# Start-of-block credits on the pacing semaphores of the attention, key-scoring and expert-gather stages, with their wait thresholds restated

A Trainium2 kernel in raw Bass, reviewed for correctness before it was run.

## The reference

~~~python
import jax
import jax.numpy as jnp
from jax import lax
import numpy as np
D_MODEL = 1024
BATCH = 1
SEQ = 512
DEPTH = 1
GRID_W = 64
CTX_LEN = 256
N_MOD = 6
EPS = 1e-6
SGU_WIDTH = 1024
SGU_GROUPS = 8
SGU_GROUP_DIM = SGU_WIDTH // SGU_GROUPS
CHUNK = 128
MLA_HEADS = 8
QK_NOPE = 128
QK_ROPE = 64
V_DIM = 128
Q_RANK = 256
KV_RANK = 128
ROPE_THETA = 10000.0
Q_BLOCK = 128
PEER_HEADS = 8
N_KEYS = 128
N_EXPERTS = N_KEYS * N_KEYS
PEER_QK = 256
PEER_HALF = PEER_QK // 2
TOPK_HALF = 16
PEER_TOPK = 16
PEER_BLOCK = 128
OFF_U = 0
OFF_V = OFF_U + SGU_WIDTH
OFF_Q = OFF_V + SGU_WIDTH
OFF_KV = OFF_Q + Q_RANK
OFF_KR = OFF_KV + KV_RANK
OFF_GA = OFF_KR + QK_ROPE
OFF_GB = OFF_GA + D_MODEL
IN_WIDTH = OFF_GB + D_MODEL
kernel_name = 'hybrid_sgu_mla_peer_dit_layer'
def rms_norm(x, g):
    xf = x.astype(jnp.float32)
    y = xf * lax.rsqrt(jnp.mean(xf * xf, axis=-1, keepdims=True) + EPS)
    return (y * g.astype(jnp.float32)).astype(x.dtype)
def modulate(h, shift, scale):
    return h * (1 + scale) + shift
def rope_1d(x, pos):
    quarter = x.shape[-1] // 2
    freqs = ROPE_THETA ** (-jnp.arange(quarter, dtype=jnp.float32) / quarter)
    ang = pos.astype(jnp.float32)[:, None] * freqs[None, :]
    shape = (x.shape[1],) + (1,) * (x.ndim - 3) + (quarter,)
    cos = jnp.cos(ang).reshape(shape).astype(x.dtype)
    sin = jnp.sin(ang).reshape(shape).astype(x.dtype)
    x1, x2 = x[..., :quarter], x[..., quarter:]
    return jnp.concatenate([x1 * cos - x2 * sin, x1 * sin + x2 * cos], axis=-1)
def axial_rope(x, rows, cols):
    half = x.shape[-1] // 2
    return jnp.concatenate([rope_1d(x[..., :half], rows), rope_1d(x[..., half:], cols)], axis=-1)
def mla_q(cq, g_q, w_uq):
    b, t, _ = cq.shape
    q = (rms_norm(cq, g_q) @ w_uq).reshape(b, t, MLA_HEADS, QK_NOPE + QK_ROPE)
    return q[..., :QK_NOPE], q[..., QK_NOPE:]
def mla_kv(ckv, g_kv, w_ukv):
    b, t, _ = ckv.shape
    kv = (rms_norm(ckv, g_kv) @ w_ukv).reshape(b, t, MLA_HEADS, QK_NOPE + V_DIM)
    return kv[..., :QK_NOPE], kv[..., QK_NOPE:]
def attend(qn, qr, kn, kr, v):
    b, t, h, _ = qn.shape
    nb = t // Q_BLOCK
    scale = (QK_NOPE + QK_ROPE) ** -0.5
    def block(args):
        qn_b, qr_b = args
        s = jnp.einsum('bqhd,bkhd->bhqk', qn_b, kn) + jnp.einsum('bqhr,bkr->bhqk', qr_b, kr)
        p = jax.nn.softmax(s.astype(jnp.float32) * scale, axis=-1).astype(v.dtype)
        return jnp.einsum('bhqk,bkhd->bqhd', p, v)
    qn_b = qn.reshape(b, nb, Q_BLOCK, h, QK_NOPE).swapaxes(0, 1)
    qr_b = qr.reshape(b, nb, Q_BLOCK, h, QK_ROPE).swapaxes(0, 1)
    o = lax.map(block, (qn_b, qr_b))
    return o.swapaxes(0, 1).reshape(b, t, h * V_DIM)
def chunk_sgu(u, v, g_sgu, w_s, b_s):
    b, t, _ = u.shape
    v = rms_norm(jax.nn.gelu(v), g_sgu).reshape(b, t // CHUNK, CHUNK, SGU_GROUPS, SGU_GROUP_DIM)
    sv = jnp.einsum('gpq,bnqgc->bnpgc', w_s, v) + b_s.T[:, :, None]
    return jax.nn.gelu(u) * sv.reshape(b, t, SGU_WIDTH)
def merge(o_a, o_b, g_a, g_b, w_pa, w_pb, w_o):
    return (jax.nn.sigmoid(g_a) * (o_a @ w_pa) + jax.nn.sigmoid(g_b) * (o_b @ w_pb)) @ w_o
def peer(h, w_pq, k1, k2, u_exp, v_exp):
    b, t, d = h.shape
    blocks = h.reshape(-1, PEER_BLOCK, d)
    def block(xb):
        q = (xb @ w_pq).reshape(PEER_BLOCK, PEER_HEADS, PEER_QK)
        s1 = jnp.einsum('thd,kd->thk', q[..., :PEER_HALF], k1).astype(jnp.float32)
        s2 = jnp.einsum('thd,kd->thk', q[..., PEER_HALF:], k2).astype(jnp.float32)
        s1t, i1 = lax.top_k(s1, TOPK_HALF)
        s2t, i2 = lax.top_k(s2, TOPK_HALF)
        n_cand = TOPK_HALF * TOPK_HALF
        cand = (s1t[..., :, None] + s2t[..., None, :]).reshape(PEER_BLOCK, PEER_HEADS, n_cand)
        cidx = (i1[..., :, None] * N_KEYS + i2[..., None, :]).reshape(PEER_BLOCK, PEER_HEADS, n_cand)
        top_s, pos = lax.top_k(cand, PEER_TOPK)
        idx = jnp.take_along_axis(cidx, pos, axis=-1)
        gw = jax.nn.softmax(top_s, axis=-1).astype(xb.dtype)
        act = jax.nn.gelu(jnp.einsum('thkd,td->thk', u_exp[idx], xb))
        return jnp.einsum('thk,thkd->td', gw * act, v_exp[idx])
    return lax.map(block, blocks).reshape(b, t, d)
def setup_inputs(seed: int = 0) -> dict:
    key = jax.random.key(seed)
    ks = jax.random.split(key, 26)
    L, D = DEPTH, D_MODEL
    def nrm(k, shape, scale):
        return jax.random.normal(k, shape, jnp.float32) * scale
    def gain(k, shape):
        return 1.0 + 0.05 * jax.random.normal(k, shape, jnp.float32)
    return {
        'x': nrm(ks[0], (BATCH, SEQ, D), 1.0),
        'c': nrm(ks[1], (BATCH, D), 1.0),
        'ctx': nrm(ks[2], (BATCH, CTX_LEN, D), 1.0),
        'c_ctx': nrm(ks[3], (D,), 1.0),
        'w_mod': nrm(ks[4], (L, D, N_MOD * D), 0.5 * D ** -0.5),
        'b_mod': nrm(ks[5], (L, N_MOD * D), 0.02),
        'g_pre1': gain(ks[6], (L, D)),
        'g_post1': gain(ks[7], (L, D)),
        'g_pre2': gain(ks[8], (L, D)),
        'g_post2': gain(ks[9], (L, D)),
        'w_in': nrm(ks[10], (L, D, IN_WIDTH), D ** -0.5),
        'g_q': gain(ks[11], (L, Q_RANK)),
        'g_kv': gain(ks[12], (L, KV_RANK)),
        'w_uq': nrm(ks[13], (L, Q_RANK, MLA_HEADS * (QK_NOPE + QK_ROPE)), Q_RANK ** -0.5),
        'w_ukv': nrm(ks[14], (L, KV_RANK, MLA_HEADS * (QK_NOPE + V_DIM)), KV_RANK ** -0.5),
        'g_sgu': gain(ks[15], (L, SGU_WIDTH)),
        'w_s': nrm(ks[16], (L, SGU_GROUPS, CHUNK, CHUNK), CHUNK ** -0.5),
        'b_s': nrm(ks[17], (L, SGU_GROUPS, CHUNK), 0.02),
        'w_pa': nrm(ks[18], (L, SGU_WIDTH, D), SGU_WIDTH ** -0.5),
        'w_pb': nrm(ks[19], (L, MLA_HEADS * V_DIM, D), (MLA_HEADS * V_DIM) ** -0.5),
        'w_o': nrm(ks[20], (L, D, D), D ** -0.5),
        'w_pq': nrm(ks[21], (L, D, PEER_HEADS * PEER_QK), D ** -0.5),
        'k1': nrm(ks[22], (L, N_KEYS, PEER_HALF), PEER_HALF ** -0.5),
        'k2': nrm(ks[23], (L, N_KEYS, PEER_HALF), PEER_HALF ** -0.5),
        'u_exp': nrm(ks[24], (L, N_EXPERTS, D), D ** -0.5),
        'v_exp': nrm(ks[25], (L, N_EXPERTS, D), D ** -0.5),
    }
def reference(x, c, ctx, c_ctx, w_mod, b_mod, g_pre1, g_post1, g_pre2, g_post2, w_in, g_q, g_kv,
              w_uq, w_ukv, g_sgu, w_s, b_s, w_pa, w_pb, w_o, w_pq, k1, k2, u_exp, v_exp):
    seq_len = x.shape[1]
    n_rows = seq_len // GRID_W
    rr, cc = jnp.meshgrid(jnp.arange(n_rows), jnp.arange(GRID_W), indexing='ij')
    rows, cols = rr.reshape(-1), cc.reshape(-1)
    for l in range(DEPTH):
        update_ctx = l < DEPTH - 1
        sh1x, sc1x, gt1x, sh2x, sc2x, gt2x = jnp.split(
            (jax.nn.silu(c) @ w_mod[l] + b_mod[l])[:, None, :], N_MOD, axis=-1)
        sh1c, sc1c, gt1c, sh2c, sc2c, gt2c = jnp.split(
            (jax.nn.silu(c_ctx) @ w_mod[l] + b_mod[l])[None, None, :], N_MOD, axis=-1)
        hx = modulate(rms_norm(x, g_pre1[l]), sh1x, sc1x)
        hc = modulate(rms_norm(ctx, g_pre1[l]), sh1c, sc1c)
        zx = hx @ w_in[l]
        zc_kv = hc @ w_in[l][:, OFF_KV:OFF_GA]
        kn_c, v_c = mla_kv(zc_kv[..., :KV_RANK], g_kv[l], w_ukv[l])
        kr_c = zc_kv[..., KV_RANK:]
        qn_x, qr_x = mla_q(zx[..., OFF_Q:OFF_KV], g_q[l], w_uq[l])
        qr_x = axial_rope(qr_x, rows, cols)
        kn_x, v_x = mla_kv(zx[..., OFF_KV:OFF_KR], g_kv[l], w_ukv[l])
        kr_x = axial_rope(zx[..., OFF_KR:OFF_GA], rows, cols)
        o_b = attend(qn_x, qr_x,
                     jnp.concatenate([kn_x, kn_c], axis=1),
                     jnp.concatenate([kr_x, kr_c], axis=1),
                     jnp.concatenate([v_x, v_c], axis=1))
        o_a = chunk_sgu(zx[..., OFF_U:OFF_V], zx[..., OFF_V:OFF_Q], g_sgu[l], w_s[l], b_s[l])
        y = merge(o_a, o_b, zx[..., OFF_GA:OFF_GB], zx[..., OFF_GB:], w_pa[l], w_pb[l], w_o[l])
        x = x + gt1x * rms_norm(y, g_post1[l])
        if update_ctx:
            zc = hc @ w_in[l][:, :OFF_KV]
            gc = hc @ w_in[l][:, OFF_GA:]
            qn_c, qr_c = mla_q(zc[..., OFF_Q:OFF_KV], g_q[l], w_uq[l])
            o_bc = attend(qn_c, qr_c, kn_c, kr_c, v_c)
            o_ac = chunk_sgu(zc[..., OFF_U:OFF_V], zc[..., OFF_V:OFF_Q], g_sgu[l], w_s[l], b_s[l])
            yc = merge(o_ac, o_bc, gc[..., :D_MODEL], gc[..., D_MODEL:], w_pa[l], w_pb[l], w_o[l])
            ctx = ctx + gt1c * rms_norm(yc, g_post1[l])
        hx2 = modulate(rms_norm(x, g_pre2[l]), sh2x, sc2x)
        x = x + gt2x * rms_norm(peer(hx2, w_pq[l], k1[l], k2[l], u_exp[l], v_exp[l]), g_post2[l])
        if update_ctx:
            hc2 = modulate(rms_norm(ctx, g_pre2[l]), sh2c, sc2c)
            ctx = ctx + gt2c * rms_norm(peer(hc2, w_pq[l], k1[l], k2[l], u_exp[l], v_exp[l]), g_post2[l])
    return x
_drawn_inputs = setup_inputs
def setup_inputs(seed=0):
    import zlib
    import numpy as np
    out = dict(_drawn_inputs(seed))
    spreads = {}
    factors = {'g_post2': 3.786, 'g_q': 3.999}
    for name, (base, spread) in spreads.items():
        noise = np.random.default_rng([zlib.crc32(name.encode()), seed]).standard_normal(out[name].shape)
        drawn = base * np.exp(spread * noise) if base else spread * noise
        out[name] = jnp.asarray(drawn.astype(out[name].dtype))
    for name, factor in factors.items():
        out[name] = (out[name] * factor).astype(out[name].dtype)
    return out
~~~

## The kernel before

This version passed the check below.

Parts that the change does not touch are left out, as marked.

~~~python
from contextlib import ExitStack, contextmanager
import numpy as np
import concourse.bass as bass
from concourse import mybir
F32 = mybir.dt.float32
U32 = mybir.dt.uint32
I32 = mybir.dt.int32
ACT = mybir.ActivationFunctionType
ALU = mybir.AluOpType
AX = mybir.AxisListType
P = 128
D = 1024
KD = D // P
SEQ = 512
CTX = 256
NT = SEQ // P
NC = CTX // P
KEYS = SEQ + CTX
NKT = KEYS // P
GRID_W = 64
EPS = 1e-6
GROUPS = 8
HEADS = 8
NOPE, ROPE, VD = 128, 64, 128
Q_RANK, KV_RANK = 256, 128
SCALE = (NOPE + ROPE) ** -0.5
OFF_U, OFF_V = 0, 1024
OFF_Q = 2048
OFF_GA = OFF_Q + Q_RANK + KV_RANK + ROPE
OFF_GB = OFF_GA + D
LATENT = Q_RANK + KV_RANK + ROPE
PH = 8
NK = 128
TOP = 16
SLOTS = PH * TOP
CH = 512
RING = 4
PI = 4
class Link:
    def __init__(self, eng, sem):
        self.eng, self.sem, self.n, self.base = eng, sem, 0, 0
    def __call__(self, ins, turn=None):
# ... lines 43 to 45 left out
        if turn is not None:
            self.eng.sem_inc(turn, 1)
    @contextmanager
    def loop(self, trips, per):
# ... lines 50 to 57 left out
def layer(nc, x, c, ctx_in, c_ctx, w_mod, b_mod, g_pre1, g_post1, g_pre2, g_post2, w_in, g_q, g_kv, w_uq, w_ukv,
# ... lines 59 to 66 left out
    FRONT = len(chunks)
    chunks += [(w_mod_k, s * CH, CH) for s in (6, 7, 8, 9, 4, 5, 10, 11)]
    MODS = len(chunks)
# ... lines 70 to 72 left out
    MERGE = len(chunks)
    chunks += [(w_pq_k, s * CH, CH) for s in range(4)]
    with ExitStack() as top:
        sems = {}
        def sem(name):
            if name not in sems:
                sems[name] = top.enter_context(nc.semaphore(name))
            return sems[name]
        def sb(name, shape, dtype=F32, scope=top):
            return scope.enter_context(nc.sbuf_tensor(name, shape, dtype))
# ... lines 83 to 91 left out
        PS = top.enter_context(nc.psum_tensor("PS", [P, 8, CH], F32))
# ... lines 93 to 111 left out
        with ExitStack() as here:
# ... lines 113 to 141 left out
            J_KR = 1 + 1 + KD + KD // 2 + NT + NC
            J_SGU = J_KR + 3 + 2 * NT + 2 + 4 + KD
            vec_in, x_in, ctx_in_s, tab_in = sem("vec_in"), sem("x_in"), sem("ctx_in"), sem("tab_in")
            full, read = sem("bank_full"), sem("bank_read")
            FULL, READ = full, read
# ... lines 147 to 151 left out
            @block.gpsimd
            def _(pool):
                nc.gpsimd.memset(ident[:, :], 0.0).then_inc(sem("ident_zero"), 1)
                nc.gpsimd.memset(eps[:, :], EPS).then_inc(sem("eps_set"), 1)
                pool.wait_ge(sem("ident_zero"), 1)
                nc.gpsimd.affine_select(out=ident[:, :], in_=ident[:, :], compare_op=ALU.not_equal, fill=1.0, base=0,
                                        pattern=[[-1, P]], channel_multiplier=1).then_inc(sem("ident_set"), 1)
                pool.wait_ge(w_load[4 % RING], 32)
                kr = w_ring[:, 4 % RING, :, Q_RANK + KV_RANK:LATENT]
                for twin in range(2):
# ... lines 162 to 277 left out
            def _(pe):
# ... lines 279 to 332 left out
                assert job == J_KR
                for kind, src, width in ((0, hT, SEQ), (1, hT, SEQ), (0, hcT, CTX)):
                    b = bank()
                    for k in range(KD):
                        last = nc.tensor.matmul(b[:, 0:width], krw[:, k, kind, :], src[:, k, :], start=k == 0, stop=k == KD - 1)
                    last.then_inc(full, 1)
                    job += 1
# ... lines 340 to 394 left out
        with ExitStack() as here:
# ... lines 396 to 410 left out
            neg_s = tmp("neg_s", [P, 2, 1])
            den = tmp("den", [P, 2, 1])
            rden = tmp("rden", [P, 2, 1])
            silu_rep = v_sb[:, 0:4, :, :].rearrange("p a b c -> p (a b c)").rearrange("p (k n) -> p k n", k=KD)
            bmod_rep = pT[:, 0:4, :].rearrange("p a n -> p (a n)").rearrange("p (g n) -> p g n", g=2)
            rep_in, pair_in, wqr_set = sem("rep_in"), sem("pair_in"), sem("wqr_set")
            proj_full, proj_read, rope_full, rope_done = sem("proj_full"), sem("proj_read"), sem("rope_full"), sem("rope_done")
            scores_full, max_done, exp_done, probs_done = sem("scores_full"), sem("max_done"), sem("exp_done"), sem("probs_done")
            pt_full, pt_copied, o_full, o_copied = sem("pt_full"), sem("pt_copied"), sem("o_full"), sem("o_copied")
            mod_full, mod_read = sem("mod_full"), sem("mod_read")
            PAIRS, PER = HEADS // 2, 2 * NT
            PROJ = 7
            block = here.enter_context(nc.Block())
            @block.sync
            def _(sp):
                sp.dma_start(cos_sb[:, :], rope_cos).then_inc(rep_in, 16)
                sp.dma_start(sin_sb[:, :], rope_sin).then_inc(rep_in, 16)
                for g, (seg, gain) in enumerate(((2, g_post1), (5, g_post2))):
                    sp.dma_start(gates[:, g, :], gain[0].partition_broadcast(P)).then_inc(rep_in, 16)
                    sp.dma_start(bmod_rep[:, g, :], b_mod[0][seg * D:(seg + 1) * D].partition_broadcast(P)).then_inc(rep_in, 16)
                def load_pair(h):
                    width = 2 * (NOPE + ROPE)
                    sp.dma_start(wq[:, :, :], w_uq[0].rearrange("(k p) n -> p k n", p=P)[:, :, bass.ds(h * width, width)]).then_inc(pair_in, 16)
                    width = 2 * (NOPE + VD)
                    sp.dma_start(wkv[:, :, :].rearrange("p h n -> p (h n)"), w_ukv[0][:, bass.ds(h * width, width)]).then_inc(pair_in, 16)
                load_pair(0)
                load_chunks(sp, FRONT + RING, MODS + RING - 1)
                sp.wait_ge(mod_full, 5)
                load(sp, MODS + RING - 1)
                with sp.Fori(1, PAIRS) as h:
                    sp.wait_ge(proj_full, h * PROJ)
                    load_pair(h)
            @block.tensor
            def _(pe):
                for s in range(4):
                    w = chunk(pe, FRONT + s)
                    for m in range(4):
                        for k in range(KD):
                            last = nc.tensor.matmul(PS[:, 0, 4 * s + m:4 * s + m + 1], w[:, k, m * P:(m + 1) * P], silu_c[:, 0, k:k + 1],
                                                    start=k == 0, stop=k == KD - 1)
                            if s and m == 0 and k == 0:
                                last.then_inc(w_used, 1)
                last.then_inc(mod_full, 1)
                pe.wait_ge(sem("rep_set"), 1)
                for s in range(4):
                    w = chunk(pe, FRONT + 4 + s)
                    for k in range(KD):
                        last = nc.tensor.matmul(PS[:, 1 + s, :], silu_rep[:, k, :], w[:, k, :], start=k == 0, stop=k == KD - 1)
                        if k == 0:
                            last.then_inc(w_used, 1)
                    last.then_inc(mod_full, 1)
                pe.wait_ge(mod_read, 5)
                with pe.Fori(0, PAIRS) as h:
                    pe.wait_ge(pair_in, h * 32 + 32)
                    pe.wait_ge(exp_done, h * PER)
                    pe.wait_ge(pt_copied, h * PER)
                    pe.wait_ge(o_copied, h * 2)
                    for i in range(2):
                        for k in range(2):
                            last = nc.tensor.matmul(PS[:, i, :], wq[:, k, i * (NOPE + ROPE):i * (NOPE + ROPE) + NOPE], cqT[:, k, :], start=k == 0, stop=k == 1)
                        last.then_inc(proj_full, 1)
                    pe.wait_ge(wqr_set, h * 6 + 6)
                    for kind in range(2):
                        for k in range(2):
                            last = nc.tensor.matmul(PS[:, 2 + kind, :], wqr[:, k, kind, :], cqT[:, k, :], start=k == 0, stop=k == 1)
                        last.then_inc(rope_full, 1)
                    for i in range(2):
                        nc.tensor.matmul(PS[:, 4 + 2 * i, :], wkv[:, i, 0:NOPE], ckvT[:, 0:SEQ], start=True, stop=True)
                        nc.tensor.matmul(PS[:, 5 + 2 * i, 0:CTX], wkv[:, i, 0:NOPE], ckvT[:, SEQ:KEYS], start=True, stop=True).then_inc(proj_full, 1)
                    for b in range(3):
                        if b < 2:
                            pe.wait_ge(proj_read, h * PROJ + b + 1)
                        else:
                            pe.wait_ge(rope_done, h + 1)
                        for t in range(2):
                            last = nc.tensor.matmul(PS[:, b, t * 2 * VD:(t + 1) * 2 * VD], ckvT[:, (2 * b + t) * P:(2 * b + t + 1) * P],
                                                    wkv[:, :, NOPE:NOPE + VD], start=True, stop=True)
                        last.then_inc(proj_full, 1)
                    def scores(n):
                        i, t, b = n // NT, n % NT, 2 * (n % 2)
                        r = slice(i * ROPE, (i + 1) * ROPE)
                        for bb, k0, k1 in ((b, 0, SEQ), (b + 1, SEQ, KEYS)):
                            nc.tensor.matmul(PS[:, bb, 0:k1 - k0], qnT[:, i, t * P:(t + 1) * P], knT[:, i, k0:k1], start=True, stop=False)
                            last = nc.tensor.matmul(PS[:, bb, 0:k1 - k0], qrT[r, t * P:(t + 1) * P], krT[r, k0:k1], start=False, stop=True)
                        last.then_inc(scores_full, 1)
                    pe.wait_ge(proj_read, h * PROJ + PROJ)
                    scores(0)
                    for n in range(PER):
                        if n + 1 < PER:
                            pe.wait_ge(exp_done, h * PER + n)
                            scores(n + 1)
                        pe.wait_ge(probs_done, h * PER + n + 1)
                        pe.wait_ge(pt_copied, h * PER + n)
                        for kt in range(NKT):
                            last = nc.tensor.transpose(PS[:, 4 + kt // 4, kt % 4 * P:(kt % 4 + 1) * P], probs[:, n % 2, kt * P:(kt + 1) * P], ident[:, :])
                        last.then_inc(pt_full, 1)
                        if n % NT == NT - 1:
                            i = n // NT
                            pe.wait_ge(pt_copied, h * PER + n + 1)
                            pe.wait_ge(o_copied, h * 2 + i)
                            for kt in range(NKT):
                                last = nc.tensor.matmul(PS[:, 6, :], v_sb[:, kt, i, :], pT[:, kt, :], start=kt == 0, stop=kt == NKT - 1)
                            last.then_inc(o_full, 1)
            @block.scalar
            def _(act):
                with act.Fori(0, PAIRS) as h:
                    act.wait_ge(pair_in, h * 32 + 32)
                    act.wait_ge(rope_full, h * 2)
                    for i in range(2):
                        src = wq[:, :, i * (NOPE + ROPE) + NOPE:(i + 1) * (NOPE + ROPE)]
                        nc.scalar.copy(wqr[:, :, 0, i * ROPE:(i + 1) * ROPE], src).then_inc(wqr_set, 1)
                        for part in range(2):
                            dst_v = wqr[:, :, 1, i * ROPE:(i + 1) * ROPE].rearrange("p k (h x q) -> p k h x q", h=2, x=2)[:, :, :, part, :]
                            src_v = src.rearrange("p k (h x q) -> p k h x q", h=2, x=2)[:, :, :, 1 - part, :]
                            nc.scalar.copy(dst_v, src_v).then_inc(wqr_set, 1)
                    job = 0
                    for dst, src in ((qnT[:, 0, :], PS[:, 0, :]), (qnT[:, 1, :], PS[:, 1, :]),
                                     (knT[:, 0, :], PS[:, 4:6, :].rearrange("p b n -> p (b n)")[:, 0:KEYS]),
                                     (knT[:, 1, :], PS[:, 6:8, :].rearrange("p b n -> p (b n)")[:, 0:KEYS]),
                                     *((v_sb[:, 2 * b:2 * b + 2, :, :].rearrange("p t i v -> p (t i v)"), PS[:, b, :]) for b in range(3))):
                        act.wait_ge(proj_full, h * PROJ + job + 1)
                        nc.scalar.copy(dst, src).then_inc(proj_read, 1)
                        job += 1
                    def exps(n):
                        act.wait_ge(max_done, h * PER + n + 1)
                        if n:
                            act.wait_ge(pt_full, h * PER + n - 1)
                        s = PS[:, 2 * (n % 2):2 * (n % 2) + 2, :].rearrange("p b n -> p (b n)")[:, 0:KEYS]
                        nc.scalar.activation(probs[:, n % 2, :], s, ACT.Exp, bias=neg_s[:, n % 2, :], scale=SCALE,
                                             accum_out=den[:, n % 2, :]).then_inc(exp_done, 1)
                    exps(0)
                    for n in range(PER):
                        if n + 1 < PER:
                            exps(n + 1)
                        act.wait_ge(pt_full, h * PER + n + 1)
                        if n % NT == 0:
                            act.wait_ge(o_full, h * 2 + n // NT)
                        src = PS[:, 4:6, :].rearrange("p b n -> p (b n)")[:, 0:KEYS].rearrange("p (k n) -> p k n", k=NKT)
                        nc.scalar.copy(pT[:, :, n % NT * P:(n % NT + 1) * P], src).then_inc(pt_copied, 1)
            @block.vector
            def _(dve):
                link = Link(dve, sem("dve_link2"))
                nc.vector.tensor_copy(silu_rep, silu_c[:, 0, :].unsqueeze(2).to_broadcast([P, KD, P])).then_inc(sem("rep_set"), 1)
                dve.wait_ge(mod_full, 1)
                link(nc.vector.tensor_tensor(mod2[:, :, :].rearrange("p a k -> p (a k)"), PS[:, 0, 0:16], cols[:, 3 * KD:5 * KD], ALU.add))
                nc.vector.scalar_tensor_tensor(out=mod2[:, 1, :], in0=mod2[:, 1, :], scalar=1.0, in1=cols[:, C_PRE2:C_PRE2 + KD],
                                               op0=ALU.add, op1=ALU.mult).then_inc(mod_read, 1)
                dve.wait_ge(rep_in, 6 * 16)
                for s in range(4):
                    dve.wait_ge(mod_full, 2 + s)
                    g, part = s // 2, slice(s % 2 * CH, (s % 2 + 1) * CH)
                    link(nc.vector.tensor_tensor(bmod_rep[:, g, part], PS[:, 1 + s, :], bmod_rep[:, g, part], ALU.add))
                    nc.vector.tensor_tensor(gates[:, g, part], bmod_rep[:, g, part], gates[:, g, part], ALU.mult).then_inc(mod_read, 1)
                LINKS = 2 + 2 * PER
                with link.loop(PAIRS, LINKS) as h:
                    for kind, table in ((0, cos_sb), (1, sin_sb)):
                        dve.wait_ge(rope_full, h * 2 + kind + 1)
                        link(nc.vector.tensor_tensor(rot[:, kind, :], PS[:, 2 + kind, :], table[:, :], ALU.mult))
                    nc.vector.tensor_tensor(qrT[:, :], rot[:, 0, :], rot[:, 1, :], ALU.add).then_inc(rope_done, 1)
                    for n in range(PER):
                        b = n % 2
                        dve.wait_ge(scores_full, h * PER + n + 1)
                        s = PS[:, 2 * b:2 * b + 2, :].rearrange("p b n -> p (b n)")[:, 0:KEYS]
                        link(nc.vector.reduce_max(top_s[:, b, :], s, AX.X))
                        nc.vector.tensor_scalar(neg_s[:, b, :], top_s[:, b, :], -SCALE, None, ALU.mult).then_inc(max_done, 1)
                        dve.wait_ge(exp_done, h * PER + n + 1)
                        link(nc.vector.reciprocal(rden[:, b, :], den[:, b, :]))
                        link_free = nc.vector.tensor_scalar(probs[:, b, :], probs[:, b, :], rden[:, b, :], None, ALU.mult)
                        link_free.then_inc(probs_done, 1)
                        if n == NT or n == PER - 1:
                            i = 0 if n == NT else 1
                            dve.wait_ge(o_full, h * 2 + i + 1)
                            link_o = nc.vector.tensor_copy(oT[:, col(h * 2 + i), :].rearrange("p a n -> p (a n)"), PS[:, 6, :])
                            link_o.then_inc(o_copied, 1)
        full3, read3 = sem("merge_full"), sem("merge_read")
        with ExitStack() as here:
            def tmp(name, shape, dtype=F32):
                return sb(name, shape, dtype, scope=here)
            mT = tmp("mT", [P, KD, SEQ])
            sig = tmp("sig", [P, 2, 2, SEQ])
            prod = tmp("prod", [P, 2, SEQ])
            ysq = tmp("ysq", [P, 2, NT])
            yroot = tmp("yroot", [P, 2, NT])
            yrstd = tmp("yrstd", [P, 2, NT])
            xn2 = mT[:, :, :].rearrange("p k n -> p (k n)").rearrange("p (t d) -> p t d", t=NT)
            sig_done, prod_done, m_done, y_full, y_read = sem("sig_done"), sem("prod_done"), sem("m_done"), sem("y_full"), sem("y_read")
            ysq_done, root3, x1_done, xn2_done = sem("ysq_done"), sem("root3"), sem("x1_done"), sem("xn2_done")
            block = here.enter_context(nc.Block())
            @block.sync
            def _(sp):
                for j in range(4):
                    sp.wait_ge(full3, 4 * 3 + j + 1)
                    load(sp, MODS + RING + j)
                for j in range(4):
                    sp.wait_ge(full3, 16 + 4 * 3 + j + 1)
                    load(sp, MODS + 2 * RING + j)
                for j in range(2):
                    sp.wait_ge(y_full, NT)
                    load(sp, MERGE + 2 + j)
            @block.tensor
            def _(pe):
                for s in range(2):
                    w = [chunk(pe, MODS + 4 * s + j) for j in range(4)]
                    for m in range(4):
                        n, b = 4 * s + m, m % 2 * 4
                        if n >= 2:
# ... lines 617 to 694 left out
        with ExitStack() as here:
# ... lines 696 to 718 left out
            k_in, q_full, q_read = sem("k_in"), sem("q_full"), sem("q_read")
            key_full, key_read, s_used, soft_in, soft_out = sem("key_full"), sem("key_read"), sem("s_used"), sem("soft_in"), sem("soft_out")
            LOW = -3.0e38
            block = here.enter_context(nc.Block())
# ... lines 723 to 726 left out
            @block.gpsimd
            def _(pool):
                nc.gpsimd.iota(iota_i[:, :], pattern=[[1, TOP]], base=0, channel_multiplier=0).then_inc(sem("iota_set"), 1)
                nc.gpsimd.memset(y2[:, :, :], 0.0).then_inc(sem("y2_zero"), 1)
# ... lines 731 to 738 left out
                        pe.wait_ge(q_read, k // 2)
                    for i in range(2):
                        for t in range(NT):
                            last = nc.tensor.transpose(PS[:, b + i, t * P:(t + 1) * P], hT[:, k + i, t * P:(t + 1) * P], ident[:, :])
                    last.then_inc(q_full, 1)
                for n in range(2 * PH):
                    w = chunk(pe, MERGE + n // 4)
                    b = n % 8
                    pe.wait_ge(q_read, 5 if n < 8 else 5 + n - 7)
                    for k in range(KD):
                        last = nc.tensor.matmul(PS[:, b, :], w[:, k, n % 4 * P:(n % 4 + 1) * P], hT[:, k, :], start=k == 0, stop=k == KD - 1)
                    last.then_inc(q_full, 1)
                pe.wait_ge(q_read, 5 + 2 * PH)
                for t in range(NT):
                    if t:
                        pe.wait_ge(key_read, t)
                    for n in range(2 * PH):
                        last = nc.tensor.matmul(PS[:, n // 4, n % 4 * NK:(n % 4 + 1) * NK], qT[:, n, t * P:(t + 1) * P], kT[:, n % 2, :], start=True, stop=True)
                    last.then_inc(key_full, 1)
            @block.scalar
            def _(act):
                act.wait_ge(q_full, 2)
                nc.scalar.copy(kT[:, :, :], PS[:, 0, 0:2 * P].rearrange("p (i n) -> p i n", i=2)).then_inc(q_read, 1)
                for k in range(0, KD, 2):
                    b = 1 + k // 2 % 2 * 2
                    act.wait_ge(q_full, 3 + k // 2)
                    src = PS[:, b:b + 2, :].rearrange("p i (t n) -> p t i n", t=NT)
                    dst = h2[:, :, k * P:(k + 2) * P].rearrange("p t (i n) -> p t i n", i=2)
                    nc.scalar.copy(dst, src).then_inc(q_read, 1)
                for n in range(2 * PH):
                    act.wait_ge(q_full, 6 + n + 1)
                    nc.scalar.copy(qT[:, n, :], PS[:, n % 8, :]).then_inc(q_read, 1)
                with act.Fori(0, NT) as t:
                    act.wait_ge(key_full, t + 1)
                    act.wait_ge(s_used, t)
                    nc.scalar.copy(s_cur[:, :, :].rearrange("p h k -> p (h k)"), PS[:, 0:4, :].rearrange("p b n -> p (b n)")).then_inc(key_read, 1)
                    act.wait_ge(soft_in, t + 1)
                    nc.scalar.activation(expo[:, :, :], expo[:, :, :], ACT.Exp).then_inc(soft_out, 1)
            @block.vector
            def _(dve):
                link = Link(dve, sem("dve_link4"))
                turn = sem("turn")
                dve.wait_ge(sem("iota_set"), 1)
                link(nc.vector.tensor_copy(iota_f[:, :], iota_i[:, :]))
                def top16(values, indices, source, rest, count):
                    for n in range(count):
                        last = nc.vector.max(values(n)[:, 0:8], source[:, n, :])
                    link(last, turn)
                    for n in range(count):
                        nc.vector.max_index(indices(n)[:, 0:8], values(n)[:, 0:8], source[:, n, :])
                        last = nc.vector.match_replace(rest[:, n, :], values(n)[:, 0:8], source[:, n, :], LOW)
                    link(last, turn)
                    for n in range(count):
                        last = nc.vector.max(values(n)[:, 8:16], rest[:, n, :])
                    link(last, turn)
                    for n in range(count):
                        last = nc.vector.max_index(indices(n)[:, 8:16], values(n)[:, 8:16], rest[:, n, :])
                    link(last, turn)
                with link.loop(NT, 23) as t:
                    dve.wait_ge(key_read, t + 1)
                    dve.sem_inc(turn, 1)
                    top16(lambda n: best[:, n, :], lambda n: best_i[:, n, :], s_cur, s_rest, 2 * PH)
                    link(nc.vector.tensor_copy(best_f[:, :, :], best_i[:, :, :]))
                    pair = best[:, :, :].rearrange("p (h i) a -> p h i a", i=2)
                    link(nc.vector.tensor_tensor(cand.rearrange("p h (a b) -> p h a b", a=TOP),
                                                 pair[:, :, 0, :].unsqueeze(3).to_broadcast([P, PH, TOP, TOP]),
                                                 pair[:, :, 1, :].unsqueeze(2).to_broadcast([P, PH, TOP, TOP]), ALU.add), turn)
                    top16(lambda n: top_v[:, n, :], lambda n: top_p[:, n * TOP:(n + 1) * TOP], cand, cand_rest, PH)
                    nc.vector.tensor_tensor(expo[:, :, :], top_v[:, :, :], top_v[:, :, 0:1].to_broadcast([P, PH, TOP]), ALU.subtract).then_inc(soft_in, 1)
                    link(nc.vector.tensor_scalar(part[:, 0, :], top_p[:, :], 4, None, ALU.logical_shift_right))
                    link(nc.vector.tensor_scalar(part[:, 1, :], top_p[:, :], 15, None, ALU.bitwise_and))
                    link(nc.vector.tensor_copy(part_f[:, :, :], part[:, :, :]))
                    index = best_f[:, :, :].rearrange("p (h i) a -> p h i a", i=2)
                    for i in range(2):
                        link(nc.vector.tensor_tensor(picks, part_f[:, i, :].unsqueeze(2).to_broadcast([P, SLOTS, TOP]),
                                                     iota_f[:, :].unsqueeze(1).to_broadcast([P, SLOTS, TOP]), ALU.is_equal))
# ... lines 815 to 818 left out
                    link(nc.vector.scalar_tensor_tensor(out=slot, in0=chosen[:, 0, :], scalar=float(NK), in1=chosen[:, 1, :], op0=ALU.mult, op1=ALU.add))
                    dve.wait_ge(soft_out, t + 1)
                    link(nc.vector.tensor_reduce(total[:, :], expo[:, :, :], AX.X, ALU.add))
                    link(nc.vector.reciprocal(total[:, :], total[:, :]))
                    link(nc.vector.tensor_tensor(gw_all[:, col(t), :].rearrange("p a (h k) -> p (a h) k", h=PH), expo[:, :, :],
                                                 total[:, :].unsqueeze(2).to_broadcast([P, PH, TOP]), ALU.mult))
                    nc.vector.memset(total[:, 0:1], 0.0).then_inc(s_used, 1)
        with ExitStack() as here:
            def tmp(name, shape, dtype=F32):
                return sb(name, shape, dtype, scope=here)
            bufs = w_ring[:, :, :, :].rearrange("p r k n -> p (r k n)").rearrange("p (w s j d) -> p w s j d", w=2, s=2, j=PI)
            u_buf, v_buf = bufs[:, 0], bufs[:, 1]
            idx_cur = tmp("idx_cur", [P, 2, PI], I32)
            dots = tmp("dots", [P, PI])
            acts = tmp("acts", [P, PI])
            coef = tmp("coef", [P, PI])
            product = tmp("product", [P, D])
            zsq = tmp("zsq", [P, NT])
            zroot = tmp("zroot", [P, NT])
            zrstd = tmp("zrstd", [P, NT])
            u_in = [[sem(f"u_in{s}{j}") for j in range(PI)] for s in range(2)]
            v_in = [[sem(f"v_in{s}{j}") for j in range(PI)] for s in range(2)]
            dots_done, acts_done, coef_done, v_used, idx_set = sem("dots_done"), sem("acts_done"), sem("coef_done"), sem("v_used"), sem("idx_set")
            out_done, z_sq, z_out = sem("out_done"), sem("z_sq"), sem("z_out")
            GROUPS_T = SLOTS // PI
            TRIPS = NT * GROUPS_T
            idx_flat = idx_all[:, :, :].rearrange("p t s -> p (t s)")
            gw_flat = gw_all[:, :, :].rearrange("p t s -> p (t s)")
            block = here.enter_context(nc.Block())
            @block.gpsimd
            def _(pool):
                def group(i, s, first):
                    g = i * 2 + s
                    if not first:
                        pool.wait_ge(v_used, (g - 1) * PI)
                        pool.sem_inc(sem("pool_turn"), 1)
                    nc.gpsimd.tensor_copy(idx_cur[:, s, :], idx_flat[:, bass.ds(g * PI, PI)]).then_inc(idx_set, 1)
                    pool.wait_ge(idx_set, g + 1)
                    pool.sem_inc(sem("pool_turn"), 1)
                    for j in range(PI):
                        at = bass.IndirectOffsetOnAxis(ap=idx_cur[:, s, j:j + 1], axis=0)
                        nc.gpsimd.indirect_dma_start(u_buf[:, s, j, :], None, u_exp[0], at).then_inc(u_in[s][j], 16)
                        nc.gpsimd.indirect_dma_start(v_buf[:, s, j, :], None, v_exp[0], at).then_inc(v_in[s][j], 16)
                pool.wait_ge(sem("y2_zero"), 1)
                group(0, 0, True)
                group(0, 1, True)
                with pool.Fori(1, TRIPS // 2) as i:
                    group(i, 0, False)
                    group(i, 1, False)
            @block.scalar
            def _(act):
                with act.Fori(0, TRIPS) as g:
                    act.wait_ge(dots_done, g * PI + PI)
                    act.wait_ge(coef_done, g)
                    nc.scalar.activation(acts[:, :], dots[:, :], ACT.Gelu_apprx_tanh).then_inc(acts_done, 1)
                act.wait_ge(v_used, TRIPS * PI)
                for t in range(NT):
                    scratch = u_buf[:, 0, t, :]
                    nc.scalar.activation(scratch, y2[:, t, :], ACT.Square, accum_out=zsq[:, t:t + 1]).then_inc(z_sq, 1)
                act.wait_ge(z_sq, NT)
                nc.scalar.activation(zroot[:, :], zsq[:, :], ACT.Sqrt, bias=eps[:, :], scale=1.0 / D).then_inc(z_sq, 1)
            @block.vector
            def _(dve):
                link = Link(dve, sem("dve_link5"))
                for t in range(NT):
                    with dve.Fori(t * GROUPS_T // 2, (t + 1) * GROUPS_T // 2) as i:
                        for s in range(2):
                            g = i * 2 + s
                            for j in range(PI):
                                dve.wait_ge(u_in[s][j], i * 16 + 16)
                                dve.wait_ge(dots_done, g * PI + j)
                                nc.vector.scalar_tensor_tensor(out=product[:, :], in0=u_buf[:, s, j, :], scalar=1.0, in1=h2[:, t, :],
                                                               op0=ALU.mult, op1=ALU.mult, accum_out=dots[:, j:j + 1]).then_inc(dots_done, 1)
                            dve.wait_ge(acts_done, g + 1)
                            nc.vector.tensor_tensor(coef[:, :], acts[:, :], gw_flat[:, bass.ds(g * PI, PI)], ALU.mult).then_inc(coef_done, 1)
                            dve.wait_ge(coef_done, g + 1)
                            for j in range(PI):
                                dve.wait_ge(v_in[s][j], i * 16 + 16)
                                dve.wait_ge(v_used, g * PI + j)
                                nc.vector.scalar_tensor_tensor(out=y2[:, t, :], in0=v_buf[:, s, j, :], scalar=coef[:, j:j + 1], in1=y2[:, t, :],
                                                               op0=ALU.mult, op1=ALU.add).then_inc(v_used, 1)
                dve.wait_ge(z_sq, NT + 1)
                link(nc.vector.reciprocal(zrstd[:, :], zroot[:, :]))
                for t in range(NT):
                    link(nc.vector.scalar_tensor_tensor(out=y2[:, t, :], in0=y2[:, t, :], scalar=zrstd[:, t:t + 1], in1=gates[:, 1, :], op0=ALU.mult, op1=ALU.mult))
                    nc.vector.tensor_tensor(x_sb[:, t, :], x_sb[:, t, :], y2[:, t, :], ALU.add).then_inc(z_out, 1)
            @block.sync
            def _(sp):
                for t in range(NT):
                    sp.wait_ge(z_out, t + 1)
                    sp.dma_start(out[0, t * P:(t + 1) * P, :], x_sb[:, t, :]).then_inc(out_done, 16)
                sp.wait_ge(out_done, NT * 16)
_INS = ['x', 'c', 'ctx', 'c_ctx', 'w_mod', 'b_mod', 'g_pre1', 'g_post1', 'g_pre2', 'g_post2', 'w_in', 'g_q', 'g_kv', 'w_uq', 'w_ukv',
        'g_sgu', 'w_s', 'b_s', 'w_pa', 'w_pb', 'w_o', 'w_pq', 'k1', 'k2', 'u_exp', 'v_exp']
def rope_tables():
    quarter = ROPE // 4
    freqs = np.float32(10000.0) ** (-np.arange(quarter, dtype=np.float32) / np.float32(quarter))
    t = np.arange(SEQ)
    ang = [pos.astype(np.float32)[None, :] * freqs[:, None] for pos in (t // GRID_W, t % GRID_W)]
    cos = np.concatenate([np.cos(a) for a in ang for _ in range(2)])
    sin = np.concatenate([s * np.sin(a) for a in ang for s in (-1, 1)])
    return (np.ascontiguousarray(np.tile(z, (2, 1)).astype(np.float32)) for z in (cos, sin))
def kernel(**inputs):
    import concourse.bacc as bacc
    from concourse.bass_utils import run_bass_kernel_spmd
    nc = bacc.Bacc("TRN2", target_bir_lowering=False, num_devices=1)
    cos, sin = rope_tables()
    arrays, args = {}, []
    for name, a in [(n, inputs[n]) for n in _INS] + [("rope_cos", cos), ("rope_sin", sin)]:
        a = np.ascontiguousarray(a)
        arrays[f"in_{name}"] = a
        args.append(nc.dram_tensor(f"in_{name}", a.shape, mybir.dt.from_np(a.dtype), kind="ExternalInput").ap())
    args.append(nc.dram_tensor("out_0", (1, SEQ, D), F32, kind="ExternalOutput").ap())
# ... lines 932 to 935 left out
~~~

## The change

Several back-pressure semaphores were waited on at a threshold of zero in the first trip of a loop, which makes the first wait carry no event at all. Each such semaphore now receives one credit from the engine that owns its later increments, issued at the head of that engine's program in the block. Every wait on those semaphores is raised by one, so the first trip waits for a real increment and later trips wait for the same work as before. Compute, data movement and buffers are unchanged.

~~~diff
--- before.py
+++ after.py
@@ -441,8 +441,11 @@
                     sp.wait_ge(proj_full, h * PROJ)
                     load_pair(h)
             @block.tensor
             def _(pe):
+                pe.sem_inc(pt_full, 1)
+                pe.sem_inc(o_full, 1)
+                pe.sem_inc(rope_full, 1)
                 for s in range(4):
                     w = chunk(pe, FRONT + s)
                     for m in range(4):
                         for k in range(KD):
@@ -461,11 +464,11 @@
                     last.then_inc(mod_full, 1)
                 pe.wait_ge(mod_read, 5)
                 with pe.Fori(0, PAIRS) as h:
                     pe.wait_ge(pair_in, h * 32 + 32)
-                    pe.wait_ge(exp_done, h * PER)
-                    pe.wait_ge(pt_copied, h * PER)
-                    pe.wait_ge(o_copied, h * 2)
+                    pe.wait_ge(exp_done, 1 + h * PER)
+                    pe.wait_ge(pt_copied, 1 + h * PER)
+                    pe.wait_ge(o_copied, 1 + h * 2)
                     for i in range(2):
                         for k in range(2):
                             last = nc.tensor.matmul(PS[:, i, :], wq[:, k, i * (NOPE + ROPE):i * (NOPE + ROPE) + NOPE], cqT[:, k, :], start=k == 0, stop=k == 1)
                         last.then_inc(proj_full, 1)
@@ -496,27 +499,29 @@
                     pe.wait_ge(proj_read, h * PROJ + PROJ)
                     scores(0)
                     for n in range(PER):
                         if n + 1 < PER:
-                            pe.wait_ge(exp_done, h * PER + n)
+                            pe.wait_ge(exp_done, 1 + h * PER + n)
                             scores(n + 1)
                         pe.wait_ge(probs_done, h * PER + n + 1)
-                        pe.wait_ge(pt_copied, h * PER + n)
+                        pe.wait_ge(pt_copied, 1 + h * PER + n)
                         for kt in range(NKT):
                             last = nc.tensor.transpose(PS[:, 4 + kt // 4, kt % 4 * P:(kt % 4 + 1) * P], probs[:, n % 2, kt * P:(kt + 1) * P], ident[:, :])
                         last.then_inc(pt_full, 1)
                         if n % NT == NT - 1:
                             i = n // NT
-                            pe.wait_ge(pt_copied, h * PER + n + 1)
-                            pe.wait_ge(o_copied, h * 2 + i)
+                            pe.wait_ge(pt_copied, 1 + h * PER + n + 1)
+                            pe.wait_ge(o_copied, 1 + h * 2 + i)
                             for kt in range(NKT):
                                 last = nc.tensor.matmul(PS[:, 6, :], v_sb[:, kt, i, :], pT[:, kt, :], start=kt == 0, stop=kt == NKT - 1)
                             last.then_inc(o_full, 1)
             @block.scalar
             def _(act):
+                act.sem_inc(exp_done, 1)
+                act.sem_inc(pt_copied, 1)
                 with act.Fori(0, PAIRS) as h:
                     act.wait_ge(pair_in, h * 32 + 32)
-                    act.wait_ge(rope_full, h * 2)
+                    act.wait_ge(rope_full, 1 + h * 2)
                     for i in range(2):
                         src = wq[:, :, i * (NOPE + ROPE) + NOPE:(i + 1) * (NOPE + ROPE)]
                         nc.scalar.copy(wqr[:, :, 0, i * ROPE:(i + 1) * ROPE], src).then_inc(wqr_set, 1)
                         for part in range(2):
@@ -533,24 +538,25 @@
                         job += 1
                     def exps(n):
                         act.wait_ge(max_done, h * PER + n + 1)
                         if n:
-                            act.wait_ge(pt_full, h * PER + n - 1)
+                            act.wait_ge(pt_full, 1 + h * PER + n - 1)
                         s = PS[:, 2 * (n % 2):2 * (n % 2) + 2, :].rearrange("p b n -> p (b n)")[:, 0:KEYS]
                         nc.scalar.activation(probs[:, n % 2, :], s, ACT.Exp, bias=neg_s[:, n % 2, :], scale=SCALE,
                                              accum_out=den[:, n % 2, :]).then_inc(exp_done, 1)
                     exps(0)
                     for n in range(PER):
                         if n + 1 < PER:
                             exps(n + 1)
-                        act.wait_ge(pt_full, h * PER + n + 1)
+                        act.wait_ge(pt_full, 1 + h * PER + n + 1)
                         if n % NT == 0:
-                            act.wait_ge(o_full, h * 2 + n // NT)
+                            act.wait_ge(o_full, 1 + h * 2 + n // NT)
                         src = PS[:, 4:6, :].rearrange("p b n -> p (b n)")[:, 0:KEYS].rearrange("p (k n) -> p k n", k=NKT)
                         nc.scalar.copy(pT[:, :, n % NT * P:(n % NT + 1) * P], src).then_inc(pt_copied, 1)
             @block.vector
             def _(dve):
                 link = Link(dve, sem("dve_link2"))
+                dve.sem_inc(o_copied, 1)
                 nc.vector.tensor_copy(silu_rep, silu_c[:, 0, :].unsqueeze(2).to_broadcast([P, KD, P])).then_inc(sem("rep_set"), 1)
                 dve.wait_ge(mod_full, 1)
                 link(nc.vector.tensor_tensor(mod2[:, :, :].rearrange("p a k -> p (a k)"), PS[:, 0, 0:16], cols[:, 3 * KD:5 * KD], ALU.add))
                 nc.vector.scalar_tensor_tensor(out=mod2[:, 1, :], in0=mod2[:, 1, :], scalar=1.0, in1=cols[:, C_PRE2:C_PRE2 + KD],
@@ -563,24 +569,24 @@
                     nc.vector.tensor_tensor(gates[:, g, part], bmod_rep[:, g, part], gates[:, g, part], ALU.mult).then_inc(mod_read, 1)
                 LINKS = 2 + 2 * PER
                 with link.loop(PAIRS, LINKS) as h:
                     for kind, table in ((0, cos_sb), (1, sin_sb)):
-                        dve.wait_ge(rope_full, h * 2 + kind + 1)
+                        dve.wait_ge(rope_full, 1 + h * 2 + kind + 1)
                         link(nc.vector.tensor_tensor(rot[:, kind, :], PS[:, 2 + kind, :], table[:, :], ALU.mult))
                     nc.vector.tensor_tensor(qrT[:, :], rot[:, 0, :], rot[:, 1, :], ALU.add).then_inc(rope_done, 1)
                     for n in range(PER):
                         b = n % 2
                         dve.wait_ge(scores_full, h * PER + n + 1)
                         s = PS[:, 2 * b:2 * b + 2, :].rearrange("p b n -> p (b n)")[:, 0:KEYS]
                         link(nc.vector.reduce_max(top_s[:, b, :], s, AX.X))
                         nc.vector.tensor_scalar(neg_s[:, b, :], top_s[:, b, :], -SCALE, None, ALU.mult).then_inc(max_done, 1)
-                        dve.wait_ge(exp_done, h * PER + n + 1)
+                        dve.wait_ge(exp_done, 1 + h * PER + n + 1)
                         link(nc.vector.reciprocal(rden[:, b, :], den[:, b, :]))
                         link_free = nc.vector.tensor_scalar(probs[:, b, :], probs[:, b, :], rden[:, b, :], None, ALU.mult)
                         link_free.then_inc(probs_done, 1)
                         if n == NT or n == PER - 1:
                             i = 0 if n == NT else 1
-                            dve.wait_ge(o_full, h * 2 + i + 1)
+                            dve.wait_ge(o_full, 1 + h * 2 + i + 1)
                             link_o = nc.vector.tensor_copy(oT[:, col(h * 2 + i), :].rearrange("p a n -> p (a n)"), PS[:, 6, :])
                             link_o.then_inc(o_copied, 1)
         full3, read3 = sem("merge_full"), sem("merge_read")
         with ExitStack() as here:
@@ -769,15 +775,16 @@
                     act.wait_ge(q_full, 6 + n + 1)
                     nc.scalar.copy(qT[:, n, :], PS[:, n % 8, :]).then_inc(q_read, 1)
                 with act.Fori(0, NT) as t:
                     act.wait_ge(key_full, t + 1)
-                    act.wait_ge(s_used, t)
+                    act.wait_ge(s_used, 1 + t)
                     nc.scalar.copy(s_cur[:, :, :].rearrange("p h k -> p (h k)"), PS[:, 0:4, :].rearrange("p b n -> p (b n)")).then_inc(key_read, 1)
                     act.wait_ge(soft_in, t + 1)
                     nc.scalar.activation(expo[:, :, :], expo[:, :, :], ACT.Exp).then_inc(soft_out, 1)
             @block.vector
             def _(dve):
                 link = Link(dve, sem("dve_link4"))
+                dve.sem_inc(s_used, 1)
                 turn = sem("turn")
                 dve.wait_ge(sem("iota_set"), 1)
                 link(nc.vector.tensor_copy(iota_f[:, :], iota_i[:, :]))
                 def top16(values, indices, source, rest, count):
@@ -849,9 +856,9 @@
             def _(pool):
                 def group(i, s, first):
                     g = i * 2 + s
                     if not first:
-                        pool.wait_ge(v_used, (g - 1) * PI)
+                        pool.wait_ge(v_used, 1 + (g - 1) * PI)
                         pool.sem_inc(sem("pool_turn"), 1)
                     nc.gpsimd.tensor_copy(idx_cur[:, s, :], idx_flat[:, bass.ds(g * PI, PI)]).then_inc(idx_set, 1)
                     pool.wait_ge(idx_set, g + 1)
                     pool.sem_inc(sem("pool_turn"), 1)
@@ -867,35 +874,37 @@
                     group(i, 1, False)
             @block.scalar
             def _(act):
                 with act.Fori(0, TRIPS) as g:
-                    act.wait_ge(dots_done, g * PI + PI)
-                    act.wait_ge(coef_done, g)
+                    act.wait_ge(dots_done, 1 + g * PI + PI)
+                    act.wait_ge(coef_done, 1 + g)
                     nc.scalar.activation(acts[:, :], dots[:, :], ACT.Gelu_apprx_tanh).then_inc(acts_done, 1)
-                act.wait_ge(v_used, TRIPS * PI)
+                act.wait_ge(v_used, 1 + TRIPS * PI)
                 for t in range(NT):
                     scratch = u_buf[:, 0, t, :]
                     nc.scalar.activation(scratch, y2[:, t, :], ACT.Square, accum_out=zsq[:, t:t + 1]).then_inc(z_sq, 1)
                 act.wait_ge(z_sq, NT)
                 nc.scalar.activation(zroot[:, :], zsq[:, :], ACT.Sqrt, bias=eps[:, :], scale=1.0 / D).then_inc(z_sq, 1)
             @block.vector
             def _(dve):
                 link = Link(dve, sem("dve_link5"))
+                for started in (coef_done, dots_done, v_used):
+                    dve.sem_inc(started, 1)
                 for t in range(NT):
                     with dve.Fori(t * GROUPS_T // 2, (t + 1) * GROUPS_T // 2) as i:
                         for s in range(2):
                             g = i * 2 + s
                             for j in range(PI):
                                 dve.wait_ge(u_in[s][j], i * 16 + 16)
-                                dve.wait_ge(dots_done, g * PI + j)
+                                dve.wait_ge(dots_done, 1 + g * PI + j)
                                 nc.vector.scalar_tensor_tensor(out=product[:, :], in0=u_buf[:, s, j, :], scalar=1.0, in1=h2[:, t, :],
                                                                op0=ALU.mult, op1=ALU.mult, accum_out=dots[:, j:j + 1]).then_inc(dots_done, 1)
                             dve.wait_ge(acts_done, g + 1)
                             nc.vector.tensor_tensor(coef[:, :], acts[:, :], gw_flat[:, bass.ds(g * PI, PI)], ALU.mult).then_inc(coef_done, 1)
-                            dve.wait_ge(coef_done, g + 1)
+                            dve.wait_ge(coef_done, 1 + g + 1)
                             for j in range(PI):
                                 dve.wait_ge(v_in[s][j], i * 16 + 16)
-                                dve.wait_ge(v_used, g * PI + j)
+                                dve.wait_ge(v_used, 1 + g * PI + j)
                                 nc.vector.scalar_tensor_tensor(out=y2[:, t, :], in0=v_buf[:, s, j, :], scalar=coef[:, j:j + 1], in1=y2[:, t, :],
                                                                op0=ALU.mult, op1=ALU.add).then_inc(v_used, 1)
                 dve.wait_ge(z_sq, NT + 1)
                 link(nc.vector.reciprocal(zrstd[:, :], zroot[:, :]))
~~~

## The check

The check is the build for the chip, then a run in the instruction-level simulator with its race detector on. The run must end, and the outputs must be finite and agree with the reference within bounds. The ways it can end:

A. it passes
B. a data race: two accesses to the same memory (SBUF, PSUM or DRAM) that nothing orders, a PSUM bank conflict among them
C. a semaphore race: a wait that different increments can meet, or an increment or clear that is not ordered with a wait and can change what the wait sees
D. deadlock or hang: instructions wait on each other for ever, whether the build finds the cycle, the simulator stops, or the run times out
E. NaN or inf turns up in an output or on the way
F. wrong values: finite, but they differ from the reference by more than the check allows
G. a read of memory that was never written or still holds another tile's data, or an access out of bounds
H. the build refuses the kernel: no space, an operand or instruction that the hardware rules do not allow, or a check of the builder such as low-precision accumulation
I. the chip stops the program with an error

## The review, before the run

The change touches ten semaphores: `pt_full`, `o_full`, `rope_full`, `exp_done`, `pt_copied`, `o_copied`, `s_used`, `coef_done`, `dots_done` and `v_used`. Three things can break: a wait left on the old count, a credit that cannot arrive, or a credit unordered with the increments it joins.

**Missed waits, attention.**
- `exp_done`: the tensor engine waits at `1 + h * PER` and `1 + h * PER + n`. The vector engine waits at `1 + h * PER + n + 1`. All are shifted.
- `pt_copied`: three tensor-engine waits, all shifted. For h=0, n=3 the output matmul waits for 5, which is the credit plus four copies, so `pT` is complete.
- `o_copied`: `1 + h * 2` and `1 + h * 2 + i`, both shifted. For h=0, i=1 it needs 2, the credit plus the first copy out of bank 6.
- `pt_full`: for h=0, `exps(2)` waits for 2, the credit plus the n=0 transposes. That protects `probs[:, 0, :]`. The `pT` copy waits for `n + 2`. Both are right.
- `o_full`: scalar `1 + h * 2 + n // NT` and vector `1 + h * 2 + i + 1`, both shifted. At n=4 the scalar engine needs 2, so the first output matmul has finished reading `pT` before it is overwritten.
- `rope_full`: scalar `1 + h * 2` protects `wqr`. Vector `1 + h * 2 + kind + 1` needs 2 and 3 in the first trip. Both are right.

**Missed waits, key scoring.** The only visible wait on `s_used` is `act.wait_ge(s_used, 1 + t)`. At t=1 it needs 2, the credit and the trip-0 memset, so `s_cur` and `expo` are free.

**Missed waits, expert stage.**
- `v_used`: at g=2 the gather waits for 5, the credit plus the four uses of group 0, so slot s=0 is free. The final scalar wait is 513, against 1 + 4·32·4 increments.
- `dots_done`: the vector engine's own waits run 1, 2, 3, 4. The scalar engine waits for 5 at g=0. Group 1 begins at 5. These agree.
- `coef_done`: scalar `1 + g`, vector `1 + g + 1`. At g=1 the scalar engine needs 2, so `acts` has been consumed.

**Credits that could be stuck.** Each `sem_inc` stands ahead of any wait in its engine's program for that block. No credit depends on another engine, so no cycle is added. Among others, trip 0 needs `rope_full >= 1`, `exp_done >= 1`, `pt_copied >= 1`, `o_copied >= 1` and `s_used >= 1`, and every one of these is met at block start.

**Ordering of increments.** Each semaphore is still raised by one engine only. The Trainium skill's PSUM page warns that a sequencer instruction does not wait for earlier engine work to complete. That is harmful when the increment trails the work it reports with no wait or drain between. Here it precedes the first engine increment and claims no work, so it cannot stand in for a later result. The count v+1 still means exactly v completed operations.

**Other checks.**
- `max_done`, `probs_done`, `proj_full`, `proj_read`, `wqr_set`, `acts_done` and `idx_set` get no credit and keep their old thresholds.
- The `Link` counters are untouched. The credits are not passed through `link`, so `LINKS` and the 23 links per trip still hold.
- Semaphore names are cached, but none of the ten appears in another visible stage. The old zero-based waits also required them to start at zero.
- The highest new value is 513; the gather semaphores already reach 64·16 = 1024.
- PSUM banks, SBUF buffers, addresses, dtypes and arithmetic are identical.

**Least trusted place.** `1 + g` and `1 + (g - 1) * PI` put an integer to the left of a loop expression, while the visible old code always adds on the right. Refusal there would show as a build error. A second, smaller doubt is how the detector treats `sem_inc` and `then_inc` on one semaphore. Program order on one engine settles that here, because each `sem_inc` precedes the engine's first increment of that semaphore.

Chances: A 89%, B 1%, C 4%, D 2%, E 0.5%, F 0.5%, G 0.5%, H 2%, I 0.5%.

Forecast: A.

## The result

The version passed the check.

## Which parts matter

Each of these was run through the same check:

- the change without its part at lines 445 to 503 (from `for s in range(4):`) of the kernel before: deadlocked ("DeadlockException: Deadlock detected! / simulate(): machine quiescent with 44 timeline(s) still parked — deadlock: /   core 0 I-1103: parked on DeviceAcquire { device: Engine { engine: PE, component: WAIT_STAGE }, role: OTHER, parts: DeviceParts { mask: 65535, mode: 0 } }")
- the change without its part at lines 509 to 537 (from `pe.wait_ge(pt_copied, h * PER + n + 1)`) of the kernel before: deadlocked ("DeadlockException: Deadlock detected! / simulate(): machine quiescent with 7 timeline(s) still parked — deadlock: /   core 0 I-1095: parked on SemWait { wait: SyncWait { sync_type: semaphore, id: 135, ant_name: Some("exp_done"), wait_mode: sem_ge_reg, wait_value: None, wait_reg: Some("PE_tmp_1092") }, receive_overhead_ns: 12 }")
- the change without its part at lines 780 to 874 (from `turn = sem("turn")`) of the kernel before: deadlocked ("DeadlockException: Deadlock detected! / simulate(): machine quiescent with 42 timeline(s) still parked — deadlock: /   core 0 I-2436: parked on DeviceAcquire { device: Engine { engine: PE, component: WAIT_STAGE }, role: OTHER, parts: DeviceParts { mask: 65535, mode: 0 } }")

## Why

The change holds because each credit and the raised waits on the same semaphore move together. After the credit, a count of v+1 means what v meant before. In the lines shown, each of the ten semaphores is raised by one engine only. Each credit stands ahead of every wait in that engine's program for its block, so it depends on nothing in that block.

**`rope_full`.** In code order, the scalar engine reaches `act.wait_ge(rope_full, 1 + h * 2)` before the copies that raise `wqr_set`. The tensor engine reaches `pe.wait_ge(wqr_set, h * 6 + 6)` before the matmuls that raise `rope_full`. At h=0 only `pe.sem_inc(rope_full, 1)` can meet the first of these.

The run without lines 445 to 503 drops that credit and keeps the raised scalar wait, and it deadlocks. The scalar engine then needs a `rope_full` that the tensor engine raises only after six `wqr_set`, and those come after the scalar wait. The message names a PE instruction parked on `WAIT_STAGE`, not a semaphore, so this cycle is read from the code.

**`exp_done`.** In code order, `pe.wait_ge(exp_done, 1 + h * PER)` comes before the projections that raise `proj_full`. The scalar engine's Exp, which raises `exp_done`, comes after `act.wait_ge(proj_full, h * PROJ + job + 1)`. At h=0 only `act.sem_inc(exp_done, 1)` meets the tensor-engine wait.

The run without lines 509 to 537 drops that credit and deadlocks. Its message shows a wait on `exp_done` with register `PE_tmp_1092`, which fits the wait at the loop head. `act.sem_inc(pt_copied, 1)` is dropped in the same run, but the wait on `pt_copied` comes later in tensor-engine order.

**`s_used`.** In code order, `act.wait_ge(s_used, 1 + t)` comes before the copy that raises `key_read`. The vector engine waits at `dve.wait_ge(key_read, t + 1)` before the memset that raises `s_used`. At t=0 only `dve.sem_inc(s_used, 1)` opens it.

The run without lines 780 to 874 drops that credit and deadlocks. That part also holds the expert stage's gather and scalar waits. The cycle read from the code lies in the earlier block; the message names only a PE instruction.

**Expert stage.** Scalar `1 + g * PI + PI` is 5 at g=0, which is the credit and four dots. The gather's `1 + (g - 1) * PI` is 5 at g=2, the credit and the four uses of group 0. The scalar wait on `v_used` is 513, against 1 + 512 increments.

**Slips in the other direction.** If a credit stays and one wait keeps its old threshold, that wait opens one event early. With `dots_done` credited, a scalar wait left at `g * PI + PI` would let Gelu read `dots` after three of the four sums. With `pt_copied` credited, the wait before the output matmul would open after three copies of four. Neither slip was run alone. All three shown runs restore some old thresholds, but each stops in a deadlock first.

**What is not settled.** No run leaves out the part between lines 537 and 780, which holds the `o_copied` credit, the scalar waits on `pt_full` and `o_full` before the `pT` copy, the vector waits in attention, and `act.wait_ge(s_used, 1 + t)`. No run leaves out the changes after line 874, with the three expert-stage credits. For those, the full pass and the counting stand alone. Both the old and the new kernel pass, so nothing shown says that the change was needed for this check; the leave-out runs show only what the raised waits need.

## On a chip

The simulator pass does not cover the timing of sequencer increments on a chip. The Trainium skill's PSUM page says a sequencer-only increment can fire before earlier engine work ends; by the code, each credit precedes the increments it joins and reports no work, so nothing should depend on that. No chip run is shown.

## The review in hindsight

The forecast was right. The deciding step was the wait-by-wait count, together with the check that each `sem_inc` "stands ahead of any wait in its engine's program for that block". The list of trip-0 needs, `rope_full >= 1`, `exp_done >= 1`, `s_used >= 1` and the rest, names the very credits whose absence, by the code, explains the three deadlocks.

One gap is real. Under stuck credits, the review showed that no cycle is added but did not trace the cycle that each credit keeps open. Following `act.wait_ge(rope_full, 1 + h * 2)` to `wqr_set` and back to the tensor engine would have shown that only this credit can open that wait in the first trip.

The two doubts named as least trusted, `1 + g` on the left of a loop expression and `sem_inc` beside `then_inc` on one semaphore, are closed by the pass: the version built, and the race detector raised nothing.

## What to carry to other kernels

When waits on a pacing semaphore are raised by one, check that its credit is issued where nothing in the loop must finish first. The leave-out runs, each of which lost a credit while at least one raised wait stayed, all deadlocked. Count the other direction too: a credit with a wait left at its old threshold opens that wait one event early, and no run here isolates that case. Place the credit ahead of the engine's own increments.
